# A change to a kernel

A Trainium2 kernel in raw Bass. Each change is traced through the code before it is run; then its result is given, and at the end why.

## The inputs

From the reference program:

~~~python
D_MODEL = 1024
BATCH = 1
SEQ = 512
DEPTH = 1
CHUNK = 64
Q_BLOCK = 128
HEAD_DIM = 64
N_HEADS_SPARSE = 8
N_HEADS_SB = 8
W_SPARSE = N_HEADS_SPARSE * HEAD_DIM
W_SB = N_HEADS_SB * HEAD_DIM
N_IDX_HEADS = 8
IDX_DIM = 64
INDEX_TOPK = 256
N_BUCKETS = 32
MAX_DISTANCE = 128
D_FF = -(-8 * D_MODEL // (3 * 256)) * 256
RMS_EPS = 1e-6
IN_SIZES = (W_SPARSE, W_SPARSE, W_SPARSE,
            N_IDX_HEADS * IDX_DIM, IDX_DIM, N_IDX_HEADS,
            W_SB, W_SB, W_SB,
            D_MODEL, D_MODEL)
IN_WIDTH = sum(IN_SIZES)
kernel_name = 'hybrid_dsa_stickbreaking_block'
_drawn_inputs = setup_inputs
def setup_inputs(seed: int = 0) -> dict:
    key = jax.random.key(seed)
    ks = jax.random.split(key, 16)
    f32 = jnp.float32
    def w(k, shape, fan_in):
        return jax.random.normal(k, shape, f32) * fan_in ** -0.5
    def gain(k):
        return 1.0 + 0.05 * jax.random.normal(k, (DEPTH, D_MODEL), f32)
    return {
        'x': jax.random.normal(ks[0], (BATCH, SEQ, D_MODEL), f32),
        'w_in': w(ks[1], (DEPTH, D_MODEL, IN_WIDTH), D_MODEL),
        'w_branch_sparse': w(ks[2], (DEPTH, W_SPARSE, D_MODEL), W_SPARSE),
        'w_branch_sb': w(ks[3], (DEPTH, W_SB, D_MODEL), W_SB),
        'w_out': w(ks[4], (DEPTH, D_MODEL, D_MODEL), D_MODEL),
        'w_gate_up': w(ks[5], (DEPTH, D_MODEL, 2 * D_FF), D_MODEL),
        'w_down': w(ks[6], (DEPTH, D_FF, D_MODEL), D_FF),
        'g_pre_mix': gain(ks[7]),
        'g_post_mix': gain(ks[8]),
        'g_pre_ffn': gain(ks[9]),
        'g_post_ffn': gain(ks[10]),
        'rel_bias': 0.5 * jax.random.normal(ks[11], (N_BUCKETS, N_HEADS_SPARSE), f32),
    }
def setup_inputs(seed=0):
    import zlib
    import numpy as np
    out = dict(_drawn_inputs(seed))
    spreads = {}
    factors = {}
    for name, (base, spread) in spreads.items():
        noise = np.random.default_rng([zlib.crc32(name.encode()), seed]).standard_normal(out[name].shape)
        drawn = base * np.exp(spread * noise) if base else spread * noise
        out[name] = __import__('jax').numpy.asarray(drawn.astype(out[name].dtype))
    for name, factor in factors.items():
        out[name] = (out[name] * factor).astype(out[name].dtype)
    return out
~~~

## The kernel

This version passes the check below. Parts that the changes do not touch are left out, as marked.

~~~python
import math
from contextlib import ExitStack
import numpy as np
import concourse.bass as bass
from concourse import mybir
F32 = mybir.dt.float32
F32R = mybir.dt.float32r
ACT = mybir.ActivationFunctionType
ALU = mybir.AluOpType
P = 128
D, S = 1024, 512
KC = D // P
TB = S // P
HD = 64
HEADS = 8
PAIRS = HEADS // 2
CHUNK = 64
TOPK = min(256, S // 4)
FF = -(-8 * D // (3 * 256)) * 256
FC = FF // P
EPS = 1e-6
BUCKETS, MAX_DISTANCE = 32, 128
W = HEADS * HD
COL_QA, COL_KA, COL_VA, COL_QI = 0, W, 2 * W, 3 * W
COL_KI = 4 * W
COL_QB = COL_KI + HD + HEADS
COL_KB, COL_VB = COL_QB + W, COL_QB + 2 * W
COL_GA = COL_QB + 3 * W
COL_GB = COL_GA + D
KW = HD + HEADS
T_QI = 0
T_QKB = T_QI + PAIRS
T_V = T_QKB + 2 * PAIRS
T_QKA = T_V + KC
T_GA = T_QKA + 2 * PAIRS
T_GB = T_GA + KC
T_BR = T_GB + KC
T_OUT = T_BR + KC
T_UP = T_OUT + KC
T_DOWN = T_UP + 2 * FC
T_END = T_DOWN + FC
PACK = {4: 0, 3: 512, 1: 896, 2: 1024}
TRI = 1280
ALL = 2 * HEADS
FILL = T_BR - T_QKA
LAST = 4
REPLACED = -3.4e38
OUTSIDE = -3.0e38
MASKED = -1.0e30
FIRST_FILL = 16
STEPS = (4, 6, 1)
def fill_range(i, part):
    first = FIRST_FILL + i * sum(STEPS) + sum(STEPS[:part])
    return first, first + STEPS[part]
def tiles_ended(first, end):
    return [k for k in range(FILL) if first < (k + 1) * KC <= end]
def t5_bucket(rel):
    half = BUCKETS // 2
    exact = half // 2
    n = abs(rel)
    if n >= exact:
        ratio = np.float32(np.log(np.float32(n) / np.float32(exact))) / np.float32(math.log(MAX_DISTANCE / exact))
        n = min(half - 1, exact + int(ratio * np.float32(half - exact)))
    return (half if rel > 0 else 0) + n
def bias_runs():
    runs = []
    for e in range(383):
        b = t5_bucket(e - 255)
        if runs and runs[-1][0] == b:
            runs[-1][2] = e + 1
        else:
            runs.append([b, e, e + 1])
    runs[-1][2] = 384
    return runs
def build(nc, x, w_in, w_branch_sparse, w_branch_sb, w_out, w_gate_up, w_down,
          g_pre_mix, g_post_mix, g_pre_ffn, g_post_ffn, rel_bias, out):
    ctx = ExitStack()
    def sem(name):
        return ctx.enter_context(nc.semaphore(name))
    top = [0]
    def sb(name, cols, dt=F32, rows=P):
        shape = [rows] + (list(cols) if isinstance(cols, (list, tuple)) else [cols])
        t = nc.alloc_sbuf_tensor_at(name, shape, dt, offset=base + top[0])
        top[0] += -(-int(np.prod(shape[1:])) * 4 // 32) * 32
        return t
    base = -(-nc.sbuf_base // 512) * 512
    h_hi, h_lo = sb("h_hi", [KC, S], F32R), sb("h_lo", [KC, S], F32R)
    raw = sb("raw", [4, 1024])
    w_hi, w_lo = sb("w_hi", [2, 1024], F32R), sb("w_lo", [2, 1024], F32R)
    ident = sb("ident", P)
    big_ident = sb("big_ident", P, F32R)
    neg_tri = sb("neg_tri", [2, P], F32R)
    rel_in_rows = sb("rel_in_rows", HEADS, rows=BUCKETS)
    sumsq, var, std, rstd = (sb(n, 4 * TB) for n in ("sumsq", "var", "std", "rstd"))
    max8 = sb("max8", [3, 8])
    w_tok = sb("w_tok", [TB, HEADS])
    far = sb("far", HEADS)
    row_max, neg_max, p_sum, p_inv = (sb(n, [2, TB]) for n in ("row_max", "neg_max", "p_sum", "p_inv"))
    rel_t = sb("rel_t", BUCKETS, rows=HEADS)
    top[0] = zone1 = -(-top[0] // 512) * 512
    proj = sb("proj", [16, S])
    v_tok = sb("v_tok", [TB, 1024])
    o_hi, o_lo = sb("o_hi", [KC, S], F32R), sb("o_lo", [KC, S], F32R)
    score = sb("score", TRI)
    zone2 = top[0]
    e_buf = sb("e_buf", [2, TRI])
    keep_buf, ends = sb("keep_buf", TRI), sb("ends", TRI)
    a_hi, a_lo = sb("a_hi", TRI, F32R), sb("a_lo", TRI, F32R)
    q_twice, k_both = sb("q_twice", [2, S], F32R), sb("k_both", [2, S], F32R)
    q_lo = sb("q_lo", [2, S], F32R)
    v_hi, v_lo = sb("v_hi", [TB, P], F32R), sb("v_lo", [TB, P], F32R)
    bias_mask = sb("bias_mask", TRI)
    toeplitz = sb("toeplitz", [2, 2 * P])
    end = top[0]
    top[0] = zone2
    x_in = sb("x_in", [TB, D])
    qi_twice, qi_lo = sb("qi_twice", [HEADS, S], F32R), sb("qi_lo", [HEADS, S], F32R)
    ki_both, ki_hi = sb("ki_both", S, F32R), sb("ki_hi", S, F32R)
    end = max(end, top[0])
    top[0] = zone2
    wi_t = sb("wi_t", S)
# ... lines 122 to 133 left out
    wd_hi, wd_lo = sb("wd_hi", [LAST, D], F32R), sb("wd_lo", [LAST, D], F32R)
# ... lines 135 to 137 left out
    silu = sb("silu", [2, S])
    y_buf = sb("y_buf", [TB, D])
    g_mix_row, g_out_row, g_ffn_row = sb("g_mix_row", D), sb("g_out_row", D), sb("g_ffn_row", D)
    assert top[0] <= zone2
    top[0] = zone2
    m_hi, m_lo = sb("m_hi", [KC, S], F32R), sb("m_lo", [KC, S], F32R)
    x1 = sb("x1", [TB, D])
    end = max(end, top[0])
    ps = ctx.enter_context(nc.psum_tensor("ps", [P, 8, 512], F32))
    flat = ps[:, :, :].rearrange("p b n -> p (b n)")
    def bank(b, cols=512):
        return ps[:, b, 0:cols]
    Z = [2 * 512, 5 * 512]
    def z(s, a, b):
        return flat[:, Z[s] + a:Z[s] + b]
    f_dram = nc.dram_tensor("f_dram", (HEADS, 384), F32, kind="Internal").ap()
    f_copies = nc.dram_tensor("f_copies", (HEADS, P, 384), F32, kind="Internal").ap()
    def sems(*names):
        return [sem(n) for n in names]
    x_in_got, x1_in = sems(*(f"x_in_got{t}" for t in range(TB))), sems(*(f"x1_in{t}" for t in range(TB)))
    small_in, first_in, kw_in, far_in = sems("small_in", "first_in", "kw_in", "far_in")
    g_mix_in, g_ffn_in, g_out_in, wsb_in = sems("g_mix_in", "g_ffn_in", "g_out_in", "wsb_in")
    f_out, stored, toep_in = sem("f_out"), sem("stored"), sems("toep_in0", "toep_in1")
    raw_in, w_hi_done, w_lo_done, tile_done = sems("raw_in", "w_hi_done", "w_lo_done", "tile_done")
    acc_free = sem("acc_free")
    squared, var_done, root_done, inverse_done = (
        sems(*(f"{n}{k}" for k in range(4))) for n in ("squared", "var_done", "root_done", "inverse_done"))
    x_normed, block_turned, h_hi_done, h_lo_done = sems("x_normed", "block_turned", "h_hi_done", "h_lo_done")
    block_done, y_normed, x1_done = sems("block_done", "y_normed", "x1_done")
    y_done = sems("y_done0", "y_done1")
    const, const_gp, const_ve, tri_in = sems("const", "const_gp", "const_ve", "tri_in")
    small_turned, small_kept, gain_spread = sems("small_turned", "small_kept", "gain_spread")
    kw_hi_done, kw_lo_done, kw_done, wi_done, w_tok_done = sems("kw_hi_done", "kw_lo_done", "kw_done", "wi_done", "w_tok_done")
    ki_hi_done, ki_halves_done, qi_hi_done, qi_lo_zeroed = sems("ki_hi_done", "ki_halves_done", "qi_hi_done", "qi_lo_zeroed")
    idx_scores, idx_relu, idx_summed = sems("idx_scores", "idx_relu", "idx_summed")
    round_max, round_replaced, mask_done = sems("round_max", "round_replaced", "mask_done")
    passed = sem("passed")
    v_done, va_kept, vb_kept = sems("v_done", "va_kept", "vb_kept")
    qk_hi_done, q_lo_done, qk_halves_done = sems("qk_hi_done", "q_lo_done", "qk_halves_done")
    v_hi_done, v_lo_done, scores_done = sems("v_hi_done", "v_lo_done", "scores_done")
    out_done, o_hi_done, o_lo_done = sems("out_done", "o_hi_done", "o_lo_done")
    ends_done, keep_done, beta_done, scan_done = sems("ends_done", "keep_done", "beta_done", "scan_done")
    a_hi_done, a_lo_done = sems("a_hi_done", "a_lo_done")
    bias_mask_done, logits_done, neg_max_done, exp_done = sems("bias_mask_done", "logits_done", "neg_max_done", "exp_done")
    p_inv_done, probs_done, probs_turned = sems("p_inv_done", "probs_done", "probs_turned")
    sigmoid_done, gated, mixed, summed = sems("sigmoid_done", "gated", "mixed", "summed")
    m_hi_done, m_lo_done = sems("m_hi_done", "m_lo_done")
    silu_done, act_done, d_hi_done, d_lo_done = sems("silu_done", "act_done", "d_hi_done", "d_lo_done")
    out_rows = out[0].rearrange("(t p) d -> p t d", p=P)
    x_rows = x[0].rearrange("(t p) d -> p t d", p=P)
# ... lines 188 to 192 left out
    def at(i, n=1):
        return bass.ds(i, n)
    @block.sync
    def _(sp):
        sp.dma_start(rel_in_rows[:, :], rel_bias).then_inc(small_in, 16)
        sp.dma_start(g_in[:, :], g_pre_mix).then_inc(small_in, 16)
        for t in range(2):
            sp.dma_start(x_in[:, t, :], x_rows[:, t, :]).then_inc(x_in_got[t], 16)
        def pair(d, j, src, first=None):
            if not isinstance(d, int) or d >= 2:
                sp.wait_ge(w_lo_done, (d - 1) * 2)
            if not isinstance(d, int) or d >= 1:
                sp.wait_ge(raw_in, d * 32)
            if first:
                first(d, j)
            for u in range(2):
                dst, s = src(raw[:, at((d % 2) * 2 + u), :], j, u)
                sp.dma_start(dst, s).then_inc(raw_in, 16)
        def cols(w, first, step_j, step_u):
            def src(dst, j, u):
                return dst.rearrange("p o (c n) -> p (o c) n", c=KC), w[:, :, at(first + j * step_j + u * step_u, P)]
            return src
        def loop(first_tile, n, src):
            with sp.Fori(0, n) as j:
                pair(j + first_tile // 2, j, src)
# ... lines 218 to 232 left out
        def v_rows(dst, j, u):
            d2 = dst.rearrange("p o (s n) -> p (o s) n", s=2)
            rows = w_in[0][at((2 * j + u) * P, P), :]
            return d2, rows[:, COL_VA:COL_VA + 2 * (COL_VB - COL_VA)].rearrange(
                "p (s n) -> p s n", s=2)[:, :, 0:W]
        loop(T_V, KC // 2, v_rows)
        def toeplitz_rows(j):
            if j >= 2:
                sp.wait_ge(bias_mask_done, j - 1)
            sp.dma_start(toeplitz[:, j % 2, :], bass.AP(
                f_copies.tensor, j * (P * 384) + (P - 1), [[383, P], [1, 2 * P]])).then_inc(toep_in[j % 2], 16)
# ... lines 244 to 255 left out
        def branch(dst, j, u):
            d2 = dst.rearrange("p o (c n) -> p (o c) n", c=KC)
            return d2[:, 0:4, :], wbr[0][:, :, at((2 * j + u) * P, P)]
        def branch_sb(d, j):
            for u in range(2):
                d2 = raw[:, at((d % 2) * 2 + u), :].rearrange("p o (c n) -> p (o c) n", c=KC)
                sp.dma_start(d2[:, 4:8, :], wbr[1][:, :, at((2 * j + u) * P, P)]).then_inc(wsb_in, 16)
            sp.wait_ge(wsb_in, j * 32 + 32)
# ... lines 264 to 267 left out
        def rows(w):
            def src(dst, j, u):
                return dst.rearrange("p o n -> p (o n)"), w[at((2 * j + u) * P, P), :]
            return src
        loop(T_OUT, KC // 2, rows(w_out[0]))
        sp.wait_ge(m_lo_done, KC)
        sp.dma_start(g_mix_row[:, :], g_post_mix[0:1, :].partition_broadcast(P)).then_inc(g_mix_in, 16)
        sp.dma_start(x1[:, 0, :], x_rows[:, 0, :]).then_inc(x1_in[0], 16)
        sp.dma_start(g_ffn_row[:, :], g_pre_ffn[0:1, :].partition_broadcast(P)).then_inc(g_ffn_in, 16)
        sp.dma_start(x1[:, 1, :], x_rows[:, 1, :]).then_inc(x1_in[1], 16)
        pair(T_UP // 2, 0, cols(wup, 0, P, FF))
        for t in (2, 3):
            sp.dma_start(x1[:, t, :], x_rows[:, t, :]).then_inc(x1_in[t], 16)
        pair(T_UP // 2 + 1, 1, cols(wup, 0, P, FF))
        sp.dma_start(g_out_row[:, :], g_post_ffn[0:1, :].partition_broadcast(P)).then_inc(g_out_in, 16)
        with sp.Fori(2, FC) as j:
            pair(j + T_UP // 2, j, cols(wup, 0, P, FF))
        loop(T_DOWN, FC // 2, rows(w_down[0]))
        for t in range(TB - 1):
            sp.wait_ge(y_done[t // 2], t % 2 + 1)
            sp.dma_start(out_rows[:, t, :], x1[:, t, :]).then_inc(stored, 16)
        for n in range(2):
            sp.wait_ge(y_done[n], 3 - n)
            half = slice(n * 512, (n + 1) * 512)
            sp.dma_start(out_rows[:, TB - 1, half], x1[:, TB - 1, half]).then_inc(stored, 16)
        sp.wait_ge(stored, 16 * (TB + 1))
    @block.tensor
    def _(pe):
        mm = nc.tensor.matmul
        def weights(t):
            pe.wait_ge(w_hi_done, t + 1)
            pe.wait_ge(w_lo_done, t + 1)
        def chunk_mms(acc, slot, c, first, last, a_hi_, a_lo_, hi=w_hi, lo=w_lo):
            whi_c = hi[:, slot, c * P:(c + 1) * P]
            wlo_c = lo[:, slot, c * P:(c + 1) * P]
            mm(acc, whi_c, a_hi_, start=first, stop=False)
            mm(acc, whi_c, a_lo_, start=False, stop=False)
            return mm(acc, wlo_c, a_hi_, start=False, stop=last)
        def proj_part(acc, slot, c0, c1):
            for c in range(c0, c1):
                ins = chunk_mms(acc, slot, c, c == 0, c == KC - 1, h_hi[:, c, :], h_lo[:, c, :])
            return ins
        def proj_blocks(i, t0, t1):
            hi, lo = (w_hi, w_lo) if i < 2 else (wu_hi, wu_lo)
            for c in range(KC):
                ins = chunk_mms(bank(i)[:, t0 * P:t1 * P], i % 2, c, c == 0, c == KC - 1,
                                h_hi[:, c, t0 * P:t1 * P], h_lo[:, c, t0 * P:t1 * P], hi, lo)
            return ins
        def proj_tile(t, e, slot, acc):
            weights(t)
            if not isinstance(e, int) or e >= 2:
                pe.wait_ge(acc_free, e - 1)
            proj_part(acc, slot, 0, KC).then_inc(tile_done, 1)
        def token_block(t, slot, act_hi_, act_lo_, first, last, hi=w_hi, lo=w_lo):
            for p, (a, w) in enumerate(((act_hi_, hi), (act_hi_, lo), (act_lo_, hi))):
                for n in range(2):
                    ins = mm(bank(2 * t + n), a[:, t * P:(t + 1) * P], w[:, slot, n * 512:(n + 1) * 512],
                             start=first and p == 0, stop=last and p == 2)
            return ins
        def token_tile(slot, act_hi_, act_lo_, first, last, order=range(TB), before=None, signal=None):
            for i, t in enumerate(order):
                if before:
                    before(i)
                ins = token_block(t, slot, act_hi_, act_lo_, first, last)
                if signal is not None and i < TB - 1:
                    ins.then_inc(signal, 1)
            return ins
        def block_by_block(end, hi, lo, acts, ready, before=None, lead=LAST):
            steps = [(t, i) for part in ((0, lead), (lead, LAST)) for t in range(2) for i in range(*part)]
            for t, i in steps + [(t, i) for t in range(2, TB) for i in range(LAST)]:
                if t == 0:
                    weights(end - LAST + i)
                    ready(i)
                if before:
                    before(t, i)
                ins = token_block(t, i, *acts[i], False, i == LAST - 1, hi, lo)
                if t == TB - 1:
                    ins.then_inc(tile_done, 1)
                elif i == LAST - 1:
                    ins.then_inc(block_done, 1)
        def turn(k, t, src):
            pe.wait_ge(x_normed, k * TB + t + 1)
            for c in range(KC):
                ins = nc.tensor.transpose(bank(2 * t + c // 4)[:, c % 4 * P:(c % 4 + 1) * P],
                                          src[:, t, c * P:(c + 1) * P], ident[:, :])
            ins.then_inc(block_turned, 1)
        def first_part(k, tile, u, t0, t1):
            if t0 == 0:
                weights(tile + u)
            pe.wait_ge(h_lo_done, k * TB + t1)
            ins = proj_blocks(u, t0, t1)
            if t1 == TB:
                ins.then_inc(tile_done, 1)
        pe.wait_ge(const, 2)
        pe.wait_ge(small_in, 32)
        mm(ps[0:HEADS, 5, 0:BUCKETS], rel_in_rows[:, :], ident[0:BUCKETS, 0:BUCKETS],
           start=True, stop=True).then_inc(small_turned, 1)
        for n in range(2):
# ... lines 366 to 390 left out
        def indexer_scores(h):
            j, s = h // 2, h % 2
            if h >= 2:
                pe.wait_ge(idx_relu, h - 1)
            if s == 0:
                pe.wait_ge(acc_free, j + 1)
            for b in (3, 2, 1):
                n, rows = (b + 1) * P, slice(b * P, (b + 1) * P)
                dst = z(s, PACK[b + 1], PACK[b + 1] + n)
                mm(dst, qi_twice[:, h, rows], ki_both[:, 0:n], start=True, stop=False)
                ins = mm(dst, qi_lo[:, h, rows], ki_hi[:, 0:n], start=False, stop=True)
            ins.then_inc(idx_scores, 1)
        pe.wait_ge(ki_halves_done, 3)
        pe.wait_ge(w_tok_done, 1)
        for u in range(2):
            for half in range(2):
# ... lines 407 to 412 left out
                ins = proj_part(bank(u), u, 4 * half, 4 * half + 4)
            ins.then_inc(tile_done, 1)
        with pe.Fori(1, PAIRS) as j:
            for u in range(2):
                proj_tile(T_QKB + 2 * j + u, PAIRS + 2 * j + u, u, bank(u))
        def v_banks(i):
            if i == TB - 1:
                pe.wait_ge(acc_free, PAIRS + 2 * PAIRS)
        pe.wait_ge(idx_relu, HEADS)
        for c in range(KC):
            weights(T_V + c)
            ins = token_tile(c % 2, h_hi[:, c, :], h_lo[:, c, :], c == 0, c == KC - 1,
                             order=(1, 2, 3, 0) if c == 0 else range(TB), before=v_banks if c == 0 else None,
                             signal=v_done if c == KC - 1 else None)
            ins.then_inc(tile_done, 1)
        def fill(first, end):
            for s in range(first, end):
                k, c = s // KC, s % KC
# ... lines 431 to 439 left out
                if c == KC - 1:
                    ins.then_inc(tile_done, 1)
        def scores(i):
            h = i % 2
# ... lines 444 to 464 left out
        def turn_probs(i):
            pe.wait_ge(probs_done, i + 1)
            if i:
                pe.wait_ge(o_lo_done, i)
            else:
                pe.wait_ge(va_kept, TB)
                pe.wait_ge(vb_kept, TB)
            for k in range(TB):
                for b in range(k, TB):
                    o, a = PACK[TB - k] + (b - k) * P, PACK[b + 1] + k * P
                    ins = nc.tensor.transpose(z(1, o, o + P), e_buf[:, i % 2, a:a + P], ident[:, :])
            ins.then_inc(probs_turned, 1)
        def attend(i):
            pe.wait_ge(v_hi_done, i // 2 + 1)
            pe.wait_ge(v_lo_done, i // 2 + 1)
            pe.wait_ge(a_lo_done, i + 1)
            for k in range(TB):
                n, a = (TB - k) * P, PACK[TB - k]
                for p, (v, pr) in enumerate(((v_hi, a_hi), (v_hi, a_lo), (v_lo, a_hi))):
                    ins = mm(z(1, k * P, S), v[:, k, :], pr[:, a:a + n],
                             start=k == 0 and p == 0, stop=k == TB - 1 and p == 2, skip_group_check=True)
            ins.then_inc(out_done, 1)
# ... lines 487 to 497 left out
        def branch(u, c0, c1):
            for c in range(c0, c1):
                ins = chunk_mms(bank(4 * u + 2 + c // 4), u, c, c % 4 == 0, c % 4 == 3, o_hi[:, c, :], o_lo[:, c, :])
            return ins
        for c in range(KC):
# ... lines 503 to 511 left out
            if c == 0:
                pe.wait_ge(o_lo_done, ALL)
            branch(c % 2, 3, 4).then_inc(tile_done, 1)
        def out_banks(i):
            if i == 0:
                pe.wait_ge(acc_free, 3 * PAIRS + FILL)
            if i >= 2:
                pe.wait_ge(mixed, KC - 3 + i)
        for c in range(KC // 2):
            pe.wait_ge(m_lo_done, c + 1)
            weights(T_OUT + c)
            token_tile(c % 2, m_hi[:, c, :], m_lo[:, c, :], c == 0, False,
                       order=(0, 2, 1, 3) if c == 0 else range(TB),
                       before=out_banks if c == 0 else None).then_inc(tile_done, 1)
        def turn_finished(t, i):
            if t == TB - 1 and i in (0, 2):
                turn(1, i // 2, y_buf)
        block_by_block(T_OUT + KC, wo_hi, wo_lo, [(m_hi[:, c, :], m_lo[:, c, :]) for c in range(KC - LAST, KC)],
                       lambda i: pe.wait_ge(m_lo_done, KC - LAST + i + 1), turn_finished)
        for i in range(4):
            first_part(1, T_UP, i, 0, 2)
# ... lines 533 to 536 left out
        def up(j):
            for u in range(2):
                for g in range(2):
                    weights(T_UP + 4 * j + 2 * u + g)
                    if g == 0:
                        pe.wait_ge(act_done, 2 * j + u + 1)
                    proj_part(bank(2 * u + g), g, 0, KC).then_inc(tile_done, 1)
        with pe.Fori(1, FC // 2) as j:
            up(j)
        def activations(c):
            pe.wait_ge(d_hi_done, c + 1)
            pe.wait_ge(d_lo_done, c + 1)
        def down(c, u, first, order=range(TB), before=None):
            weights(c + T_DOWN)
            activations(c)
            token_tile(u, d_hi[:, u, :], d_lo[:, u, :], first, False, order=order, before=before).then_inc(tile_done, 1)
        def down_banks(i):
            if i == 0:
                pe.wait_ge(act_done, 1 + FC)
            if i == TB - 1:
                pe.wait_ge(act_done, 2 + FC)
        down(0, 0, True, order=(0, 2, 3, 1), before=down_banks)
        down(1, 1, False)
        with pe.Fori(1, (FC - LAST) // 2) as j:
            for u in range(2):
                down(j * 2 + u, u, False)
        block_by_block(T_END, wd_hi, wd_lo, [(h_hi[:, i, :], h_lo[:, i, :]) for i in range(LAST)],
                       lambda i: activations(FC - LAST + i), lead=2)
    @block.scalar
    def _(sc):
        run = nc.scalar.activation
        def split(d, u):
            sc.wait_ge(raw_in, d * 32 + 32)
            if not isinstance(d, int) or d >= 1:
                sc.wait_ge(tile_done, d * 2 + (u - 1))
            run(w_hi[:, at(u), :], raw[:, at((d % 2) * 2 + u), :], ACT.Copy).then_inc(w_hi_done, 1)
        def read_out(t, u, slot, scale):
            sc.wait_ge(tile_done, t + 1)
            run(proj[:, at(slot), :], ps[:, at(u), :], ACT.Copy, scale=scale).then_inc(acc_free, 1)
        def split_qk(i):
            g, h = i // 2, i % 2
            r = slice(HD * h, HD * h + HD)
            sc.wait_ge(acc_free, 2 * g + (PAIRS + 2))
            if i >= 2:
                sc.wait_ge(scores_done, i - 1)
            run(q_twice[r, h, :], proj[r, 2 * g, :], ACT.Copy).then_inc(qk_hi_done, 1)
            run(k_both[r, h, :], proj[r, 2 * g + 1, :], ACT.Copy).then_inc(qk_hi_done, 1)
        def split_v(g):
            if g == 0:
                sc.wait_ge(vb_kept, TB)
            else:
                sc.wait_ge(out_done, 2 * g)
            first = (g * P + W) % (2 * W)
            run(v_hi[:, :, :], v_tok[:, :, first:first + P], ACT.Copy).then_inc(v_hi_done, 1)
        def square(k, t, src, dst):
            run(dst, src, ACT.Square, accum_out=sumsq[:, k * TB + t:k * TB + t + 1]).then_inc(squared[k], 1)
        def root(k, t):
            i = slice(k * TB + t, k * TB + t + 1)
            sc.wait_ge(var_done[k], t + 1)
            run(std[:, i], var[:, i], ACT.Sqrt).then_inc(root_done[k], 1)
        def block_banks(t):
            return flat[:, 2 * t * 512:(2 * t + 2) * 512].rearrange("p (c n) -> p c n", n=P)
        def round_turned(k, t):
            sc.wait_ge(block_turned, k * TB + t + 1)
            run(h_hi[:, :, t * P:(t + 1) * P], block_banks(t), ACT.Copy).then_inc(h_hi_done, 1)
        def square_x(t):
            sc.wait_ge(x_in_got[t], 16)
            if t:
                sc.wait_ge(squared[0], t)
            square(0, t, x_in[:, t, :], x_square[:, :])
        nc.scalar.preload_act_table(ACT.Sqrt)
# ... lines 608 to 624 left out
        for t in range(PAIRS):
# ... lines 626 to 629 left out
            split((t + 2) // 2, t % 2)
            sc.wait_ge(tile_done, t + 1)
            for h in range(2):
                r, o = slice(HD * h, HD * h + HD), slice(HD - HD * h, P - HD * h)
                run(qi_twice[r, 2 * t + h, :], ps[r, t % 2, :], ACT.Copy).then_inc(qi_hi_done, 1)
                run(qi_twice[o, 2 * t + h, :], ps[r, t % 2, :], ACT.Copy).then_inc(qi_hi_done, 1)
        def keep_sb(j, u):
            split(j + (T_QKB // 2 + 1), u)
            read_out(j * 2 + (T_QKB + u), u, j * 2 + u, HD ** -0.5 if u == 0 else 1.0)
# ... lines 639 to 654 left out
        for t in range(TB):
            sc.wait_ge(*((v_done, t + 1) if t < TB - 1 else (tile_done, T_V + KC)))
            run(v_tok[:, t, 0:W], bank(2 * t), ACT.Copy).then_inc(va_kept, 1)
        split(T_QKA // 2, 1)
        split_v(0)
        nc.scalar.preload_act_table(ACT.Sigmoid)
        def tile_end(k):
            sc.wait_ge(tile_done, T_QKA + k + 1)
            slot = k + KC if k < KC else k - KC
            if k >= KC:
                g = slot // 2
                if k % 2 == 0:
                    sc.wait_ge(q_lo_done, 2 * g + 4)
                else:
                    sc.wait_ge(qk_halves_done, 4 * g + 4)
            run(proj[:, slot, :], bank(k % 2), ACT.Copy,
                scale=HD ** -0.5 if k < KC and k % 2 == 0 else 1.0).then_inc(acc_free, 1)
            split((T_QKA + k + 2) // 2, k % 2)
        def tiles(first, end):
            for k in tiles_ended(first, end):
                tile_end(k)
        def keep_and_break(i):
            sc.wait_ge(scores_done, i + 1)
            if i:
                sc.wait_ge(probs_done, i)
            run(keep_buf[:, :], z(0, 0, TRI), ACT.Sigmoid, scale=-1.0).then_inc(keep_done, 1)
            if i >= 2:
                sc.wait_ge(probs_turned, i - 1)
            run(e_buf[:, i % 2, :], z(0, 0, TRI), ACT.Sigmoid).then_inc(beta_done, 1)
        def softmax(i):
            sc.wait_ge(neg_max_done, i - HEADS + 1)
            h = i % 2
            for b in (3, 2, 0, 1):
                e = e_buf[:, h, PACK[b + 1]:PACK[b + 1] + (b + 1) * P]
                ins = run(e, e, ACT.Exp, bias=neg_max[:, h, b:b + 1], accum_out=p_sum[:, h, b:b + 1])
            ins.then_inc(exp_done, 1)
        def turned_hi(i):
            sc.wait_ge(probs_turned, i + 1)
            run(a_hi[:, :], z(1, 0, TRI), ACT.Copy).then_inc(a_hi_done, 1)
        def out_hi(i):
            r, chunk = HD * (i % 2), (i // 2 + PAIRS) % KC
            sc.wait_ge(out_done, i + 1)
            run(o_hi[r:r + HD, chunk, :], ps[r:r + HD, 5, :], ACT.Copy).then_inc(o_hi_done, 1)
        def gate(slot):
            sc.wait_ge(acc_free, 3 * PAIRS + KC + slot + 1)
            run(proj[:, slot, :], proj[:, slot, :], ACT.Sigmoid).then_inc(sigmoid_done, 1)
# ... lines 701 to 734 left out
        for c in range(KC // 2, KC):
            sc.wait_ge(raw_in, (T_OUT + c) // 2 * 32 + 32)
            sc.wait_ge(m_lo_done, KC)
            run(wo_hi[:, c - KC // 2, :], raw[:, (T_OUT + c) % 4, :], ACT.Copy).then_inc(w_hi_done, 1)
        def square_sum(k, t, end_tile, blocks):
            if t < TB - 1:
                sc.wait_ge(block_done, blocks + t + 1)
            else:
                sc.wait_ge(tile_done, end_tile)
            square(k, t, ps[:, 2 * t:2 * t + 2, :].rearrange("p b n -> p (b n)"), y_buf[:, t, :])
        def square_x1(t):
            sc.wait_ge(x1_done, t + 1)
            square(2, t, x1[:, t, :], y_buf[:, t, :])
        nc.scalar.preload_act_table(ACT.Sqrt)
        def square_out(t):
            square_sum(1, t, T_OUT + KC, 0)
        def first_norm(t):
            square_out(t)
            root(1, t)
        def second_norm(t):
            square_x1(t)
            root(2, t)
        first_norm(0)
        for u in range(2):
            sc.wait_ge(raw_in, T_UP // 2 * 32 + 32)
            sc.wait_ge(tile_done, T_OUT + KC // 2 - 1 + u)
            run(w_hi[:, u, :], raw[:, (T_UP + u) % 4, :], ACT.Copy).then_inc(w_hi_done, 1)
        second_norm(0)
# ... lines 763 to 776 left out
        def round_act(c, u):
            sc.wait_ge(act_done, c + 3)
            run(d_hi[:, at(u), :], act[:, at(c), :], ACT.Copy).then_inc(d_hi_done, 1)
        def up(j):
            for u in range(2):
                split(j * 2 + (T_UP // 2 + u + 1), 0)
                sc.wait_ge(act_done, j * 2 + (u + 1))
                run(silu[:, u, :], bank(2 * u), ACT.Silu).then_inc(silu_done, 1)
                split(j * 2 + (T_UP // 2 + u + 1), 1)
        sc.wait_ge(raw_in, T_UP // 2 * 32 + 96)
        for u in range(2):
            sc.wait_ge(tile_done, T_UP + u + 1)
            run(w_hi[:, u, :], raw[:, (T_UP + u) % 4, :], ACT.Copy).then_inc(w_hi_done, 1)
            if u == 0:
                run(silu[:, 0, :], bank(0), ACT.Silu).then_inc(silu_done, 1)
        sc.wait_ge(tile_done, T_UP + 3)
        run(silu[:, 1, :], bank(2), ACT.Silu).then_inc(silu_done, 1)
        with sc.Fori(1, FC // 2 - 1) as j:
            up(j)
        round_act(0, 0)
        round_act(1, 1)
        up(FC // 2 - 1)
        with sc.Fori(0, (FC - LAST) // 2 - 1) as j:
            for u in range(2):
                split(j + (T_DOWN // 2 + 1), u)
                round_act(j * 2 + (u + 2), u)
        sc.wait_ge(d_lo_done, 2 * LAST)
        for i in range(LAST):
            c = FC - LAST + i
            sc.wait_ge(raw_in, (T_DOWN + c) // 2 * 32 + 32)
            run(wd_hi[:, i, :], raw[:, (T_DOWN + c) % 4, :], ACT.Copy).then_inc(w_hi_done, 1)
            run(h_hi[:, i, :], act[:, c, :], ACT.Copy).then_inc(d_hi_done, 1)
        nc.scalar.preload_act_table(ACT.Sqrt)
        for t in range(TB):
            square_sum(3, t, T_END, TB - 1)
            root(3, t)
    @block.gpsimd
    def _(gp):
        sub = ALU.subtract
        nc.gpsimd.memset(one_row[:, :], 1.0).then_inc(const, 1)
        nc.gpsimd.memset(ident[:, :], 0.0).then_inc(const_gp, 1)
        gp.wait_ge(const_gp, 1)
        nc.gpsimd.affine_select(ident[:, :], ident[:, :], pattern=[[-1, P]], base=0, channel_multiplier=1,
                                compare_op=ALU.not_equal, fill=1.0).then_inc(const, 1)
        nc.gpsimd.memset(zeros8[:, :], 0.0).then_inc(const_gp, 1)
        nc.gpsimd.memset(tri_f[:, :, :], -1.0).then_inc(const_gp, 1)
        gp.wait_ge(const_gp, 3)
        nc.gpsimd.affine_select(tri_f[:, :, :], tri_f[:, :, :], pattern=[[0, 2], [1, P]], base=0, channel_multiplier=-1,
                                compare_op=ALU.is_ge, fill=0.0).then_inc(tri_in, 1)
        def split(d, u):
            gp.wait_ge(w_hi_done, d * 2 + (u + 1))
            nc.gpsimd.tensor_tensor(w_lo[:, at(u), :], raw[:, at((d % 2) * 2 + u), :], w_hi[:, at(u), :], sub).then_inc(w_lo_done, 1)
        def split_qk(i, tiles):
            g, h = i // 2, i % 2
            r = slice(HD * h, HD * h + HD)
            gp.wait_ge(w_lo_done, tiles)
            gp.wait_ge(q_lo_done, i + 2)
            gp.wait_ge(qk_hi_done, 2 * i + 1)
            nc.gpsimd.tensor_tensor(q_lo[r, h, :], proj[r, 2 * g, :], q_twice[r, h, :], sub).then_inc(q_lo_done, 1)
            gp.wait_ge(q_lo_done, i + 3)
        def split_v(g):
            gp.wait_ge(v_hi_done, g + 1)
            first = (g * P + W) % (2 * W)
            nc.gpsimd.tensor_tensor(v_lo[:, :, :], v_tok[:, :, first:first + P], v_hi[:, :, :], sub).then_inc(v_lo_done, 1)
        def bias_and_mask(j):
            gp.wait_ge(toep_in[j % 2], j // 2 * 16 + 16)
# ... lines 843 to 855 left out
        for h in range(2):
            if h:
                gp.wait_ge(qi_lo_zeroed, h)
            nc.gpsimd.memset(qi_lo[HD - HD * h:P - HD * h, h::2, :].bitcast(F32), 0.0).then_inc(qi_lo_zeroed, 1)
        gp.wait_ge(qi_lo_zeroed, 2)
        split(0, 0)
# ... lines 862 to 873 left out
        for h in range(2):
            if h:
                gp.wait_ge(q_lo_done, h)
            nc.gpsimd.memset(q_lo[HD - HD * h:P - HD * h, h, :].bitcast(F32), 0.0).then_inc(q_lo_done, 1)
        gp.wait_ge(q_lo_done, 2)
        split_qk(0, T_V + 2)
# ... lines 880 to 882 left out
        split_v(0)
        def tiles(first, end):
            for k in tiles_ended(first, end):
                split((T_QKA + k + 2) // 2, k % 2)
        def tiles_before(end):
            return T_QKA + 2 + len(tiles_ended(0, end))
        tiles(0, 8)
# ... lines 890 to 893 left out
        for i in range(ALL):
# ... lines 895 to 903 left out
            tiles(*fill_range(i, 1))
            if i % 2 and i + 1 < ALL:
                split_v((i + 1) // 2)
            tiles(*fill_range(i, 2))
        with gp.Fori(T_BR // 2 + 1, T_OUT // 2 + 2) as d:
            for u in range(2):
                split(d, u)
        for c in range(KC // 2, KC):
            gp.wait_ge(w_hi_done, T_OUT + c + 1)
            nc.gpsimd.tensor_tensor(wo_lo[:, c - KC // 2, :], raw[:, (T_OUT + c) % 4, :], wo_hi[:, c - KC // 2, :],
                                    sub).then_inc(w_lo_done, 1)
        split(T_UP // 2, 0)
        split(T_UP // 2, 1)
        for u in range(2):
            gp.wait_ge(w_hi_done, T_UP + u + 3)
            nc.gpsimd.tensor_tensor(wu_lo[:, u, :], raw[:, (T_UP + 2 + u) % 4, :], wu_hi[:, u, :], sub).then_inc(w_lo_done, 1)
        with gp.Fori(T_UP // 2 + 2, (T_END - LAST) // 2) as d:
            for u in range(2):
                split(d, u)
        gp.wait_ge(d_lo_done, 4 * LAST)
        for i in range(LAST):
            t = T_END - LAST + i
            gp.wait_ge(w_hi_done, t + 1)
            nc.gpsimd.tensor_tensor(wd_lo[:, i, :], raw[:, t % 4, :], wd_hi[:, i, :], sub).then_inc(w_lo_done, 1)
        for t, cols in ((0, D), (1, D), (TB - 1, 512)):
            gp.wait_ge(y_normed, TB + t + 1)
            nc.gpsimd.tensor_tensor(x1[:, t, 0:cols], x1[:, t, 0:cols], y_buf[:, t, 0:cols], ALU.add).then_inc(y_done[0], 1)
    @block.vector
    def _(ve):
        stt, tt, ts = nc.vector.scalar_tensor_tensor, nc.vector.tensor_tensor, nc.vector.tensor_scalar
        sub = ALU.subtract
        def variance(k, t):
            i = slice(k * TB + t, k * TB + t + 1)
            ve.wait_ge(squared[k], t + 1)
            ts(var[:, i], sumsq[:, i], 1.0 / D, EPS, ALU.mult, ALU.add).then_inc(var_done[k], 1)
        def inverse(k, t):
            i = slice(k * TB + t, k * TB + t + 1)
            ve.wait_ge(root_done[k], t + 1)
            nc.vector.reciprocal(rstd[:, i], std[:, i]).then_inc(inverse_done[k], 1)
            ve.wait_ge(inverse_done[k], t + 1)
        def scale_rows(k, t, dst, src, gain):
            inverse(k, t)
            stt(dst, src, rstd[:, k * TB + t:k * TB + t + 1], gain, ALU.mult, ALU.mult).then_inc(x_normed, 1)
        def rest_turned(k, t):
            ve.wait_ge(h_hi_done, k * TB + t + 1)
            tt(h_lo[:, :, t * P:(t + 1) * P], flat[:, 2 * t * 512:(2 * t + 2) * 512].rearrange("p (c n) -> p c n", n=P),
               h_hi[:, :, t * P:(t + 1) * P], sub).then_inc(h_lo_done, 1)
        ve.sem_inc(act_done, 2)
        ve.wait_ge(small_turned, 1)
        nc.vector.tensor_copy(rel_t[:, :], ps[0:HEADS, 5, 0:BUCKETS]).then_inc(small_kept, 1)
        for t in range(TB):
            variance(0, t)
            if t == 0:
                ve.wait_ge(gain_spread, 1)
# ... lines 958 to 964 left out
        ve.wait_ge(kw_hi_done, 1)
        tt(kw_lo[:, :, :], kw_raw[:, :, :], kw_hi[:, :, :], sub).then_inc(kw_lo_done, 1)
        ve.wait_ge(tri_in, 1)
        nc.vector.tensor_copy(neg_tri[:, :, :], tri_f[:, :, :]).then_inc(const_ve, 1)
        ve.wait_ge(const, 1)
        ts(big_ident[:, :], ident[:, :], -MASKED, None, ALU.mult).then_inc(const_ve, 1)
        for t in range(PAIRS):
            if t == 2:
                ve.wait_ge(ki_hi_done, 2)
                tt(ki_both[HD:P, :], ps[0:HD, 2, :], ki_hi[0:HD, :], sub).then_inc(ki_halves_done, 1)
                nc.vector.tensor_copy(ki_both[0:HD, :], ki_hi[0:HD, :]).then_inc(ki_halves_done, 1)
                nc.vector.tensor_copy(ki_hi[HD:P, :], ki_hi[0:HD, :]).then_inc(ki_halves_done, 1)
# ... lines 977 to 1022 left out
        def other_halves(i):
            g, h = i // 2, i % 2
            r, o = slice(HD * h, HD * h + HD), slice(HD - HD * h, P - HD * h)
            ve.wait_ge(qk_hi_done, 2 * i + 2)
            nc.vector.tensor_copy(q_twice[o, h, :], q_twice[r, h, :]).then_inc(qk_halves_done, 1)
            tt(k_both[o, h, :], proj[r, 2 * g + 1, :], k_both[r, h, :], sub).then_inc(qk_halves_done, 1)
        other_halves(0)
        other_halves(1)
# ... lines 1031 to 1037 left out
        for t in range(TB):
            ve.wait_ge(*((v_done, t + 1) if t < TB - 1 else (tile_done, T_V + KC)))
            nc.vector.tensor_copy(v_tok[:, t, W:2 * W], bank(2 * t + 1)).then_inc(vb_kept, 1)
        def kept_after(i):
            ve.wait_ge(keep_done, i + 1)
            nc.vector.tensor_tensor_scan(keep_buf[:, ::-1], keep_buf[:, ::-1], ends[:, ::-1], 1.0,
                                         ALU.mult, ALU.max).then_inc(scan_done, 1)
        def break_probs(i):
            e = e_buf[:, i % 2, 0:TRI - 1]
            ve.wait_ge(beta_done, i + 1)
            ve.wait_ge(scan_done, i + 1)
            tt(e, e, keep_buf[:, 1:TRI], ALU.mult).then_inc(probs_done, 1)
        def logits_and_max(i):
            j, h = i - HEADS, i % 2
            ve.wait_ge(scores_done, i + 1)
            ve.wait_ge(bias_mask_done, j + 1)
            ve.wait_ge(probs_turned, i - 1)
            for b in (3, 2, 0, 1):
                a, n = PACK[b + 1], (b + 1) * P
                ins = nc.vector.tensor_tensor_reduce(e_buf[:, h, a:a + n], z(0, a, a + n), bias_mask[:, a:a + n],
                                                     1.0, -3.4e38, ALU.add, ALU.max, row_max[:, h, b:b + 1])
            ins.then_inc(logits_done, 1)
            ve.wait_ge(logits_done, j + 1)
            ts(neg_max[:, h, :], row_max[:, h, :], -1.0, None, ALU.mult).then_inc(neg_max_done, 1)
        def normalise(i):
            j, h = i - HEADS, i % 2
            ve.wait_ge(exp_done, j + 1)
            nc.vector.reciprocal(p_inv[:, h, :], p_sum[:, h, :]).then_inc(p_inv_done, 1)
            ve.wait_ge(p_inv_done, j + 1)
            for b in (3, 2, 0, 1):
                e = e_buf[:, h, PACK[b + 1]:PACK[b + 1] + (b + 1) * P]
                ins = ts(e, e, p_inv[:, h, b:b + 1], None, ALU.mult)
            ins.then_inc(probs_done, 1)
        def turned_lo(i):
            ve.wait_ge(a_hi_done, i + 1)
            tt(a_lo[:, :], z(1, 0, TRI), a_hi[:, :], sub).then_inc(a_lo_done, 1)
        def rest_out(i):
            r, chunk = slice(HD * (i % 2), HD * (i % 2) + HD), (i // 2 + PAIRS) % KC
            ve.wait_ge(o_hi_done, i + 1)
            tt(o_lo[r, chunk, :], ps[r, 5, :], o_hi[r, chunk, :], sub).then_inc(o_lo_done, 1)
        ve.wait_ge(ends_done, 2)
        kept_after(0)
# ... lines 1080 to 1094 left out
        for c in range(KC):
            u = c % 2
            ve.wait_ge(sigmoid_done, 2 * c + 2 if c else 3)
            ve.wait_ge(tile_done, T_BR + c + 1)
            tt(proj[:, c, :], proj[:, c, :], bank(4 * u + 2), ALU.mult).then_inc(gated, 1)
            tt(proj[:, KC + c, :], proj[:, KC + c, :], bank(4 * u + 3), ALU.mult).then_inc(mixed, 1)
            ve.wait_ge(gated, c + 1)
            ve.wait_ge(mixed, c + 1)
            tt(proj[:, c, :], proj[:, c, :], proj[:, KC + c, :], ALU.add).then_inc(summed, 1)
            ve.wait_ge(summed, c + 1)
            nc.vector.tensor_copy(m_hi[:, c, :], proj[:, c, :]).then_inc(m_hi_done, 1)
            ve.wait_ge(m_hi_done, c + 1)
            tt(m_lo[:, c, :], proj[:, c, :], m_hi[:, c, :], sub).then_inc(m_lo_done, 1)
        def scale_sum(k, norm, t, gain):
            inverse(norm, t)
            stt(y_buf[:, t, :], ps[:, 2 * t:2 * t + 2, :].rearrange("p b n -> p (b n)"),
                rstd[:, norm * TB + t:norm * TB + t + 1], gain[:, :], ALU.mult, ALU.mult).then_inc(y_normed, 1)
        def residual(k, t, done):
            ve.wait_ge(y_normed, k * TB + t + 1)
            tt(x1[:, t, :], x1[:, t, :], y_buf[:, t, :], ALU.add).then_inc(done, 1)
        ve.wait_ge(g_mix_in, 16)
        ve.wait_ge(g_ffn_in, 16)
        def scale_out(t):
            scale_sum(0, 1, t, g_mix_row)
        def norm_x1(t):
            scale_rows(2, t, y_buf[:, t, :], x1[:, t, :], g_ffn_row[:, :])
        def out_sum(t):
            variance(1, t)
            scale_out(t)
        def sum_x1(t):
            ve.wait_ge(x1_in[t], 16)
            residual(0, t, x1_done)
        def second_norm(t):
            variance(2, t)
            norm_x1(t)
# ... lines 1130 to 1143 left out
        def up(j):
            for u in range(2):
                ve.wait_ge(silu_done, j * 2 + (u + 1))
                ve.wait_ge(tile_done, j * 4 + (T_UP + 2 * u + 2))
                tt(act[:, at(j * 2 + u), :], silu[:, at(u), :], ps[:, 2 * u + 1:2 * u + 2, :], ALU.mult).then_inc(act_done, 1)
        def rest_act(j):
            for u in range(2):
                ve.wait_ge(d_hi_done, j * 2 + (u + 1))
                tt(d_lo[:, at(u), :], act[:, at(j * 2 + u), :], d_hi[:, at(u), :], sub).then_inc(d_lo_done, 1)
        with ve.Fori(0, FC // 2 - 1) as j:
            up(j)
        rest_act(0)
        up(FC // 2 - 1)
        with ve.Fori(1, (FC - LAST) // 2) as j:
            rest_act(j)
        for i in range(LAST):
            c = FC - LAST + i
            ve.wait_ge(d_hi_done, c + 1)
            tt(h_lo[:, i, :], act[:, c, :], h_hi[:, i, :], sub).then_inc(d_lo_done, 1)
        ve.wait_ge(g_out_in, 16)
        for t in range(TB - 1):
            variance(3, t)
            scale_sum(1, 3, t, g_out_row)
        residual(1, TB - 2, y_done[1])
        variance(3, TB - 1)
        inverse(3, TB - 1)
        t, i = TB - 1, 3 * TB + TB - 1
        for n in range(2):
            half = slice(n * 512, (n + 1) * 512)
            stt(y_buf[:, t, half], bank(2 * t + n), rstd[:, i:i + 1], g_out_row[:, half], ALU.mult, ALU.mult).then_inc(y_normed, 1)
        ve.wait_ge(y_normed, 2 * TB + 1)
        half = slice(512, D)
        tt(x1[:, t, half], x1[:, t, half], y_buf[:, t, half], ALU.add).then_inc(y_done[1], 1)
    ctx.close()
_INS = ["x", "w_in", "w_branch_sparse", "w_branch_sb", "w_out", "w_gate_up", "w_down",
        "g_pre_mix", "g_post_mix", "g_pre_ffn", "g_post_ffn", "rel_bias"]
def kernel(**inputs):
    import concourse.bacc as bacc
    from concourse.bass_utils import run_bass_kernel_spmd
    nc = bacc.Bacc("TRN2", target_bir_lowering=False, num_devices=1)
    arrays, args = {}, []
    for name in _INS:
        a = np.ascontiguousarray(inputs[name])
        arrays[f"in_{name}"] = a
        args.append(nc.dram_tensor(f"in_{name}", a.shape, mybir.dt.from_np(a.dtype), kind="ExternalInput").ap())
    args.append(nc.dram_tensor("out", (1, S, D), F32, kind="ExternalOutput").ap())
    build(nc, *args)
    return run_bass_kernel_spmd(nc, [arrays], core_ids=[0]).results[0]["out"]
~~~

## The check

Each version is built for the chip and then run in the instruction-level simulator with its race detector on. The run must end, and the outputs must be finite and agree with the reference within bounds. A version can fail by a data race, a semaphore race, a deadlock, NaN or inf, wrong values, a read of memory that it has not written, or a refusal by the build. The simulator fills memory that was never written with NaN and refuses most reads of bytes that still belong to an earlier tile.

## Change 1, to the kernel above

~~~diff
--- before.py
+++ after.py
@@ -91,7 +91,7 @@
     big_ident = sb("big_ident", P, F32R)
     neg_tri = sb("neg_tri", [2, P], F32R)
     rel_in_rows = sb("rel_in_rows", HEADS, rows=BUCKETS)
-    sumsq, var, std, rstd = (sb(n, 4 * TB) for n in ("sumsq", "var", "std", "rstd"))
+    sumsq, var, std, rstd = (sb(n, 4 * TB + 1) for n in ("sumsq", "var", "std", "rstd"))
     max8 = sb("max8", [3, 8])
     w_tok = sb("w_tok", [TB, HEADS])
     far = sb("far", HEADS)
@@ -164,7 +164,7 @@
         sems(*(f"{n}{k}" for k in range(4))) for n in ("squared", "var_done", "root_done", "inverse_done"))
     x_normed, block_turned, h_hi_done, h_lo_done = sems("x_normed", "block_turned", "h_hi_done", "h_lo_done")
     block_done, y_normed, x1_done = sems("block_done", "y_normed", "x1_done")
-    y_done = sems("y_done0", "y_done1")
+    y_done, half_var = sems("y_done0", "y_done1"), sem("half_var")
     const, const_gp, const_ve, tri_in = sems("const", "const_gp", "const_ve", "tri_in")
     small_turned, small_kept, gain_spread = sems("small_turned", "small_kept", "gain_spread")
     kw_hi_done, kw_lo_done, kw_done, wi_done, w_tok_done = sems("kw_hi_done", "kw_lo_done", "kw_done", "wi_done", "w_tok_done")
@@ -287,7 +287,7 @@
             sp.wait_ge(y_done[t // 2], t % 2 + 1)
             sp.dma_start(out_rows[:, t, :], x1[:, t, :]).then_inc(stored, 16)
         for n in range(2):
-            sp.wait_ge(y_done[n], 3 - n)
+            sp.wait_ge(y_done[1], 2 + n)
             half = slice(n * 512, (n + 1) * 512)
             sp.dma_start(out_rows[:, TB - 1, half], x1[:, TB - 1, half]).then_inc(stored, 16)
         sp.wait_ge(stored, 16 * (TB + 1))
@@ -332,9 +332,16 @@
                 if signal is not None and i < TB - 1:
                     ins.then_inc(signal, 1)
             return ins
-        def block_by_block(end, hi, lo, acts, ready, before=None, lead=LAST):
+        def block_in_halves(t, hi, lo, acts):
+            for n in range(2):
+                for i, (a_h, a_l) in enumerate(acts):
+                    for p, (a, w) in enumerate(((a_h, hi), (a_h, lo), (a_l, hi))):
+                        ins = mm(bank(2 * t + n), a[:, t * P:(t + 1) * P], w[:, i, n * 512:(n + 1) * 512],
+                                 start=False, stop=i == LAST - 1 and p == 2)
+                ins.then_inc(tile_done if n else block_done, 1)
+        def block_by_block(end, hi, lo, acts, ready, before=None, lead=LAST, blocks=TB):
             steps = [(t, i) for part in ((0, lead), (lead, LAST)) for t in range(2) for i in range(*part)]
-            for t, i in steps + [(t, i) for t in range(2, TB) for i in range(LAST)]:
+            for t, i in steps + [(t, i) for t in range(2, blocks) for i in range(LAST)]:
                 if t == 0:
                     weights(end - LAST + i)
                     ready(i)
@@ -561,7 +568,8 @@
             for u in range(2):
                 down(j * 2 + u, u, False)
         block_by_block(T_END, wd_hi, wd_lo, [(h_hi[:, i, :], h_lo[:, i, :]) for i in range(LAST)],
-                       lambda i: activations(FC - LAST + i), lead=2)
+                       lambda i: activations(FC - LAST + i), lead=2, blocks=TB - 1)
+        block_in_halves(TB - 1, wd_hi, wd_lo, [(h_hi[:, i, :], h_lo[:, i, :]) for i in range(LAST)])
     @block.scalar
     def _(sc):
         run = nc.scalar.activation
@@ -807,9 +815,17 @@
             run(wd_hi[:, i, :], raw[:, (T_DOWN + c) % 4, :], ACT.Copy).then_inc(w_hi_done, 1)
             run(h_hi[:, i, :], act[:, c, :], ACT.Copy).then_inc(d_hi_done, 1)
         nc.scalar.preload_act_table(ACT.Sqrt)
-        for t in range(TB):
+        for t in range(TB - 1):
             square_sum(3, t, T_END, TB - 1)
             root(3, t)
+        for n in range(2):
+            if n == 0:
+                sc.wait_ge(block_done, 2 * (TB - 1) + 1)
+            else:
+                sc.wait_ge(tile_done, T_END)
+            k = 4 * TB - 1 + n
+            run(silu[:, n, :], bank(2 * TB - 2 + n), ACT.Square, accum_out=sumsq[:, k:k + 1]).then_inc(squared[3], 1)
+        root(3, TB - 1)
     @block.gpsimd
     def _(gp):
         sub = ALU.subtract
@@ -925,9 +941,9 @@
             t = T_END - LAST + i
             gp.wait_ge(w_hi_done, t + 1)
             nc.gpsimd.tensor_tensor(wd_lo[:, i, :], raw[:, t % 4, :], wd_hi[:, i, :], sub).then_inc(w_lo_done, 1)
-        for t, cols in ((0, D), (1, D), (TB - 1, 512)):
+        for t in range(2):
             gp.wait_ge(y_normed, TB + t + 1)
-            nc.gpsimd.tensor_tensor(x1[:, t, 0:cols], x1[:, t, 0:cols], y_buf[:, t, 0:cols], ALU.add).then_inc(y_done[0], 1)
+            nc.gpsimd.tensor_tensor(x1[:, t, :], x1[:, t, :], y_buf[:, t, :], ALU.add).then_inc(y_done[0], 1)
     @block.vector
     def _(ve):
         stt, tt, ts = nc.vector.scalar_tensor_tensor, nc.vector.tensor_tensor, nc.vector.tensor_scalar
@@ -1165,15 +1181,21 @@
             variance(3, t)
             scale_sum(1, 3, t, g_out_row)
         residual(1, TB - 2, y_done[1])
-        variance(3, TB - 1)
-        inverse(3, TB - 1)
-        t, i = TB - 1, 3 * TB + TB - 1
-        for n in range(2):
-            half = slice(n * 512, (n + 1) * 512)
-            stt(y_buf[:, t, half], bank(2 * t + n), rstd[:, i:i + 1], g_out_row[:, half], ALU.mult, ALU.mult).then_inc(y_normed, 1)
+        t, i = TB - 1, 4 * TB - 1
+        halves = [slice(n * 512, (n + 1) * 512) for n in range(2)]
+        ve.wait_ge(block_done, 2 * (TB - 1) + 1)
+        tt(y_buf[:, t, halves[0]], bank(2 * t), g_out_row[:, halves[0]], ALU.mult).then_inc(y_normed, 1)
+        ve.wait_ge(squared[3], TB)
+        ts(var[:, i + 1:i + 2], sumsq[:, i:i + 1], 1.0 / D, EPS, ALU.mult, ALU.add).then_inc(half_var, 1)
+        ve.wait_ge(tile_done, T_END)
+        tt(y_buf[:, t, halves[1]], bank(2 * t + 1), g_out_row[:, halves[1]], ALU.mult).then_inc(y_normed, 1)
+        ve.wait_ge(squared[3], TB + 1)
+        ve.wait_ge(half_var, 1)
+        ts(var[:, i:i + 1], sumsq[:, i + 1:i + 2], 1.0 / D, var[:, i + 1:i + 2], ALU.mult, ALU.add).then_inc(var_done[3], 1)
+        inverse(3, t)
         ve.wait_ge(y_normed, 2 * TB + 1)
-        half = slice(512, D)
-        tt(x1[:, t, half], x1[:, t, half], y_buf[:, t, half], ALU.add).then_inc(y_done[1], 1)
+        for half in halves:
+            stt(x1[:, t, half], y_buf[:, t, half], rstd[:, i:i + 1], x1[:, t, half], ALU.mult, ALU.add).then_inc(y_done[1], 1)
     ctx.close()
 _INS = ["x", "w_in", "w_branch_sparse", "w_branch_sb", "w_out", "w_gate_up", "w_down",
         "g_pre_mix", "g_post_mix", "g_pre_ffn", "g_post_ffn", "rel_bias"]
~~~

### Trace

1. The diff, hunk by hunk.
- `sumsq, var, std, rstd` grow from 16 to 17 columns.
- A new semaphore `half_var` is added.
- SP's last two stores now both wait on `y_done[1]`, for 2 and then 3.
- PE: new `block_in_halves`. `block_by_block` gains `blocks=TB`, which bounds its tail. The T_END call passes `blocks=TB - 1` and is followed by `block_in_halves(TB - 1, ...)` on banks 6 and 7.
- ACT: the final loop stops at t=2. Two Square halves then read banks 6 and 7 into `silu` and `sumsq` columns 15 and 16, followed by `root(3, TB - 1)`.
- GpSimd: the residual half for t=3 is removed.
- VectorE: the tail multiplies by the gain per half, builds the variance from two sums, and adds with a fused `stt`.

2. Space and sizes. 17 fp32 columns are 68 bytes, padded to 96 instead of 64, so four buffers add 128 bytes before the 512-byte rounding of `zone1`. The growth is at most 512 bytes. Column indices are `k = 4*4-1+n`, so 15 and 16, both inside 17. `var[:, 16]` is written by VectorE under `half_var`, and `var[:, 15]` under `var_done[3]`. All stay in bounds.

3. `block_done` by hand. At T_OUT the default blocks=4 gives t=0,1,2 one increment each at i=3, total 3. At T_END with blocks=3, t=0 and 1 come from the lead parts and t=2 from the tail, each adding one at i=3, total 6. `block_in_halves` at n=0 adds one, total 7. ACT and VectorE wait for `2 * (TB - 1) + 1` = 7. ACT's `square_sum(3, t, T_END, TB - 1)` waits for 4, 5, 6 at t=0,1,2. These counts meet.

4. `tile_done` by hand. Is T_END still reached? FF = 11*256 = 2816, so FC = 22. The down phase starts at T_DOWN and owes 22 increments to reach T_END = T_DOWN + FC. `down(0)` and `down(1)` give 2. The Fori runs j = 1..8 (since (22-4)//2 = 9) with two each, giving 16. That is 18.
In the old tail, `if t == TB - 1: ins.then_inc(tile_done, 1)` stood inside the step loop and fired for every i = 0,1,2,3 of t=3, adding 4 and making 22.

5. The new tail. With blocks=3 the step list is t=0 and 1 with i in (0,1), then t=0 and 1 with i in (2,3), then t=2 with i=0..3. No step has t == 3, so `block_by_block` adds nothing to `tile_done`. In `block_in_halves`, `ins.then_inc(tile_done if n else block_done, 1)` stands at the level of `for i`, outside the i and p loops, so it runs once per n. n=0 feeds `block_done`; n=1 adds a single 1 to `tile_done`. The down phase therefore adds 18 + 1 = 19, and the semaphore ends at T_END - 3.

6. Could the count entering this phase be above T_DOWN, so that T_END is still reached? The T_OUT phase adds 4 from `token_tile` and 4 from its unchanged `block_by_block`, which is KC. The up phase adds one per tile, and VectorE's `up` waits for exactly `j * 4 + (T_UP + 2 * u + 2)`. Some increments lie in omitted lines, but the old `square_sum` for t=3 waited for T_END before reading banks 6 and 7. A surplus of even one would have released that read before the last matmul group ended, a race in the version stated to pass. The entering count is thus T_DOWN, and the shortfall of 3 stands. The diff shows no other change to a `tile_done` increment.

7. Who waits. ACT at n=1 runs `sc.wait_ge(tile_done, T_END)`. VectorE runs `ve.wait_ge(tile_done, T_END)` before the second gain multiply. PE has issued its last instruction and no other engine increments `tile_done`. ACT then never gives `squared[3]` its fifth increment, and VectorE never reaches `var_done[3]` for t=3. `y_done[1]` stays at 1 from `residual(1, TB - 2, y_done[1])`, so SP stops at `sp.wait_ge(y_done[1], 2)`. Three engines remain stuck on every schedule.

8. Bank 6 before the hang. After `block_done` 7, ACT's Square reads `bank(6)` and VectorE's `tt` reads `bank(2 * t)` = `bank(6)`. Nothing orders these two reads. The Trainium skill's PSUM page says that ScalarE and VectorE reads of one bank and quadrant at the same time raise a collision, read against read included. So a bank conflict is possible.
Does it have to happen? After root(3, 2), ACT goes straight to its wait, while VectorE still has `inverse`, a 1024-wide `scale_sum` and a 1024-wide residual. ACT's read may be over before VectorE arrives, so an overlap depends on the schedule. No bytes are written by either read, so it is not an ordinary data race on contents.

9. Remaining counts.
- `squared[3]` would go 3, 4, 5 against waits TB = 4 and TB + 1 = 5.
- `y_normed` is 4 + 3 + 2 = 9 = 2*TB + 1.
- SP's `y_done[1]` waits of 1, 2, 3 match residual plus two `stt`.
- GpSimd gives `y_done[0]` two increments, matching t=0 and 1.
All of these would fit if the T_END wait could pass.

10. Operands. `ts(var[:, i:i + 1], sumsq[:, i + 1:i + 2], 1.0 / D, var[:, i + 1:i + 2], ...)` uses a [P, 1] scalar, which the VectorE page of the Trainium skill allows. Each `tt` has one PSUM input and one SBUF input, within the limit of one from PSUM. The arithmetic is sum0/D + EPS + sum1/D, the full variance, and gain times value times rstd plus x1 is the same result as before. The matmuls use `start=False` onto groups already opened by `down(0, ...)`, in banks 6 and 7. No refusal appears here.

11. Weighing. The lost three `tile_done` increments stop the run on every schedule: ACT and VectorE wait for T_END while PE finishes at T_END - 3. The unordered read pair on bank 6 comes earlier in program order but is a conflict only if the two reads overlap, and VectorE's longer path makes overlap unsure. The forecast is a deadlock, with a bank conflict as the second possibility.

Verdict before the run: it deadlocks (chance of passing: 3 in 100).

### Result

The version failed with a data race.

~~~text
PsumBankConflict: PSUM bank conflict (core 0): DVE READ(ps) and the earlier Activation READ(ps) both use PSUM bank 6, partitions 0-31, and nothing orders them: the earlier instruction is Activation instruction #416 and engine DVE is only synchronized with Activation instructions through #415.
Prior Instruction I-4354 : ACT Activation wait:S[block_done]>=7 out=[dt.float32@silu_112_set:[[1024, 128], [1, 512]], dt.float32@sumsq_58_set+15:[[17, 128], [1, 1]]] in=[dt.float32@ps_set+3072:[[4096, 128], [1, 512]], 0, 1, 0] func=ActivationFunctionType.Square  update:S[squared3]++1
Current Instruction I-5500 : DVE TensorTensor wait:S[block_done]>=7 out=[dt.float32@y_buf_113_set+3072:[[4096, 128], [1, 512]]] in=[dt.float32@ps_set+3072:[[4096, 128], [1, 512]], dt.float32@g_out_row_115_set:[[1024, 128], [1, 512]]] op=AluOpType.mult  update:S[y_normed]++1
~~~

## Trying a fix

Step 8 found this fault: ACT #416, the Square, and DVE I-5500 both read bank 6 after `block_done` 7. DVE must wait for `squared[3]` 4, and likewise 5 before bank 7. Steps 5 to 7's missing three `tile_done` increments also need a lower wait.

~~~diff
--- before.py
+++ after.py
@@ -823,5 +823,5 @@
                 sc.wait_ge(block_done, 2 * (TB - 1) + 1)
             else:
-                sc.wait_ge(tile_done, T_END)
+                sc.wait_ge(tile_done, T_END - LAST + 1)
             k = 4 * TB - 1 + n
             run(silu[:, n, :], bank(2 * TB - 2 + n), ACT.Square, accum_out=sumsq[:, k:k + 1]).then_inc(squared[3], 1)
@@ -1184,11 +1184,9 @@
         t, i = TB - 1, 4 * TB - 1
         halves = [slice(n * 512, (n + 1) * 512) for n in range(2)]
-        ve.wait_ge(block_done, 2 * (TB - 1) + 1)
+        ve.wait_ge(squared[3], TB)
         tt(y_buf[:, t, halves[0]], bank(2 * t), g_out_row[:, halves[0]], ALU.mult).then_inc(y_normed, 1)
-        ve.wait_ge(squared[3], TB)
         ts(var[:, i + 1:i + 2], sumsq[:, i:i + 1], 1.0 / D, EPS, ALU.mult, ALU.add).then_inc(half_var, 1)
-        ve.wait_ge(tile_done, T_END)
+        ve.wait_ge(squared[3], TB + 1)
         tt(y_buf[:, t, halves[1]], bank(2 * t + 1), g_out_row[:, halves[1]], ALU.mult).then_inc(y_normed, 1)
-        ve.wait_ge(squared[3], TB + 1)
         ve.wait_ge(half_var, 1)
         ts(var[:, i:i + 1], sumsq[:, i + 1:i + 2], 1.0 / D, var[:, i + 1:i + 2], ALU.mult, ALU.add).then_inc(var_done[3], 1)
~~~

ACT's Squares raise `squared[3]` to 4 and 5, so each VectorE read follows ACT's read of its bank and, through it, the PE group. The down phase adds 18 + 1 to `tile_done`, which meets `T_END - LAST + 1`. Neither Square waits for the new VectorE lines, so no cycle forms. The remaining risk is a slip in the variance or final `stt` lines, which have not yet run. A pass is likely. Chance of passing: 92 in 100.

The patched version passed the check.

The run confirms that the patched version passes as a whole; it was not run on a chip. The patch cures the bank conflict by ordering each VectorE read after ACT's Square, and gives up only the overlap of those two reads of one bank; work on bank 6 can still overlap PE's bank 7 group. The lower `tile_done` wait was not tested alone. PE's increment in `block_in_halves` was another place to mend the count.

## Why change 1 failed

The deciding rule is in the message and in the Trainium skill's PSUM page: accesses by two engines to one bank and quadrant must be ordered, read against read included. In the passing kernel VectorE read banks 6 and 7 only after `variance` and `inverse`, hence after ACT's Square. By that page a chip is harmed when the reads overlap: colliding reads mostly return wrong data, and the run completes with status 1004.

The second fault, the hang on T_END, rests on a plain rule: a wait for at least a count passes only if the increments reach it. No run reached that hang.

The trace in hindsight. Step 8 found the very pair, "Nothing orders these two reads", then set it aside: "an overlap depends on the schedule". Step 11 ranked the hang first on that ground. The assumption that a conflict counts only when the reads coincide was not checked. The check's race detector gives the fault as two reads of one bank where "nothing orders them", and the result counts this as a data race. The pair comes before the wait for T_END on both engines, so it is met first however long VectorE's path is.

Step 8 also stopped at bank 6. The n=1 Square and the second `tt` both read bank 7 on the wait for T_END, and VectorE's earlier wait for `squared[3]` at TB covers only the n=0 Square. Had that count been reached, this pair would have been the same fault, which no step noted.

Steps 4 to 7 hold: the patched version, whose ACT wait is T_END - 3, runs to its end, which agrees with their count of 18 + 1 = 19 against 22. Its VectorE waits for `squared[3]` in place of `tile_done`.

To carry over. When a change lets two engines access one PSUM bank and quadrant, look for what orders the two accesses, even if both are reads; an unordered pair is a fault for the race detector whether or not the accesses coincide, and it precedes a hang that stands later in program order on both engines.
